# A change to a kernel

A Trainium2 kernel in Tile. Each change is traced through the code before it is run; then its result is given, and at the end why.

## The inputs

From the reference program:

~~~python
D_MODEL = 1024
BATCH = 1
SEQ = 256
DEPTH = 2
N_A_LAYERS = DEPTH // 2
N_B_LAYERS = DEPTH - N_A_LAYERS
EPS = 1e-6
NEG_INF = -1e30
ROPE_THETA = 10000.0
GLA_HEADS = 4
GLA_DK = D_MODEL // (2 * GLA_HEADS)
GLA_DV = D_MODEL // GLA_HEADS
GLA_GATE_RANK = 16
GLA_TAU = 16.0
GLA_CHUNK = 64
GLA_IN = 2 * GLA_HEADS * GLA_DK + 2 * GLA_HEADS * GLA_DV + GLA_GATE_RANK
NSA_HEADS = 16
NSA_KV_HEADS = 4
NSA_GROUP = NSA_HEADS // NSA_KV_HEADS
NSA_HEAD_DIM = D_MODEL // NSA_HEADS
CMP_BLOCK = 32
CMP_STRIDE = 16
CMP_HIDDEN = 4 * NSA_HEAD_DIM
SEL_BLOCK = 64
SEL_TOPK = 16
WINDOW = 512
NSA_QCHUNK = 32
NSA_IN = NSA_HEADS * NSA_HEAD_DIM + 3 * NSA_HEADS
NSA_KV_OUT = 6 * NSA_KV_HEADS * NSA_HEAD_DIM
FORCE_SCORE = 1e4
FFN_DIM = 2816
CONV_WIDTH = 3
gather_blocks = jax.vmap(jax.vmap(lambda blocks, ix: blocks[ix]))
DEPTH_2 = 1
CHUNK = 64
N_META = 16
D_MIX = D_MODEL
M_HEADS = 4
M_HEAD_DIM = (D_MIX // 2) // M_HEADS
M_WIDTH = M_HEADS * M_HEAD_DIM
CONV_W = 4
F_HEADS = 8
def setup_inputs(seed=0):
    out = dict(first_inputs(seed))
    for name, value in second_inputs(seed + 1).items():
        if name != "x":
            out[name + "_2"] = value
    return out
def setup_inputs(seed=0):
    import zlib
    import numpy as np
    out = dict(_drawn_inputs(seed))
    spreads = {}
    factors = {'gla_norm': 3.693,
     'kv_norm': 8.0,
     'cmp_pe_k': 8.0,
     'cmp_pe_v': 6.925,
     'norm_mix_2': 4.118,
     'b_igate_2': 64.0,
     'm_out_norm_2': 21.805,
     'f_q_norm_2': 8.0,
     'f_k_norm_2': 8.0,
     'norm_ffn_2': 22.996}
    for name, (base, spread) in spreads.items():
        noise = np.random.default_rng([zlib.crc32(name.encode()), seed]).standard_normal(out[name].shape)
        drawn = base * np.exp(spread * noise) if base else spread * noise
        out[name] = __import__('jax').numpy.asarray(drawn.astype(out[name].dtype))
    for name, factor in factors.items():
        out[name] = (out[name] * factor).astype(out[name].dtype)
    return out
~~~

## The kernel

This version passes the check below. Parts that the changes do not touch are left out, as marked.

~~~python
from contextlib import ExitStack
import concourse.bass as bass
import concourse.tile as tile
from concourse import mybir
F32 = mybir.dt.float32
F32R = mybir.dt.float32r
BF = mybir.dt.bfloat16
I32 = mybir.dt.int32
U32 = mybir.dt.uint32
AF = mybir.ActivationFunctionType
ALU = mybir.AluOpType
AX = mybir.AxisListType.X
PSUM = bass.MemoryType.PSUM
D = 1024
KT = 8
T = 256
NMETA = 16
L2 = T + NMETA
FF = 2816
NF = FF // 128
EPS = 1e-6
NEG = -1e30
class Pack:
    def __init__(self):
        self.parts, self.at, self.n = [], {}, 0
    def add(self, name, a):
        import numpy as np
        a = np.asarray(a, dtype=np.float32).reshape(128, -1)
        self.at[name] = (self.n, self.n + a.shape[1])
        self.n += a.shape[1]
        self.parts.append(a)
    def array(self):
        import numpy as np
        return np.ascontiguousarray(np.concatenate(self.parts, axis=1))
GAINS = ("gla", "ffn0", "kv", "mix1", "ffn1", "fin", "mix2", "ffn2")
GLA_LEVELS = (64, 32, 16, 8, 4, 2, 1)
MASKED = (16, 8, 4, 2, 1)
def prep(inp):
# ... lines 39 to 41 left out
    def cols(v):
        return v.reshape(-1, 128).T
    def wunits(w):
        k, f = w.shape
        return np.ascontiguousarray(w.reshape(k // 128, 128, f // 128, 128).transpose(2, 1, 0, 3)).reshape(f // 128, 128, k)
    def tunits(w):
        k, f = w.shape
        return np.ascontiguousarray(w.reshape(k // 256, 2, 128, f // 512, 512).transpose(3, 0, 2, 1, 4)).reshape(f // 512 * (k // 256), 128, 1024)
    A = {}
# ... lines 51 to 53 left out
    PS = Pack()
# ... lines 55 to 63 left out
    A["gla_a"] = wunits(np.concatenate([wa, w[:, 512:1024], w[:, 0:512]], axis=1))
    A["gla_b"] = tunits(w[:, 1024:3072])
    A["gla_up"] = g["gla_w_alpha_up"][0]
    A["gla_o"] = tunits(g["gla_w_o"][0])
    PG = Pack()
# ... lines 69 to 87 left out
    PN = Pack()
# ... lines 89 to 91 left out
    PN.add("cos", np.tile(np.cos(ang), (4, 1)))
    PN.add("sin", np.tile(np.sin(ang), (4, 1)))
# ... lines 94 to 100 left out
        PN.add(f"dup{e}", (p == 64 * e + c % 64))
    PN.add("swap", (p == (c + 64) % 128))
    PN.add("causal", np.where(c > p, np.float32(NEG), np.float32(0.0)))
    n = np.arange(16)
    ok = np.stack([(n * 16 + 31 <= t0 + np.arange(128)[:, None]) & (n < 15) for t0 in (0, 128)], axis=1)
    PN.add("cmask", np.where(ok, np.float32(0.0), np.float32(NEG)))
    PN.add("cones", ok.astype(np.float32))
    PN.add("rep", np.where((p < 16) & (c % 16 == p), 1.0, 0.0))
    PN.add("blk", np.broadcast_to((np.arange(8)[None, :] == p // 16), (128, 8)))
    for n in "kv":
        PN.add(f"pe{n}", np.stack([np.concatenate([g[f"cmp_pe_{n}"].reshape(16, 2, 64)[:, par, :].T for par in range(2)])])[0])
    w2 = g["cmp_k_w2"].reshape(2, 128, 1, 64).transpose(1, 0, 2, 3)
    PN.add("w2k", np.concatenate([w2, w2], axis=2))
    PN.add("w2v", g["cmp_v_w2"].reshape(2, 128, 64).transpose(1, 0, 2))
    A["cn"] = PN.array()
    w = g["w_in_2"][0]
    zc = lambda n: z((D, n), w.dtype)
    wg = np.concatenate([w[:, 2048:2052], zc(28), w[:, 2052:2056], zc(28), w[:, 3592:3600], zc(56)], axis=1)
    A["m_w"] = wunits(np.concatenate([wg, w[:, 0:1024]], axis=1))
    A["m_t"] = tunits(np.concatenate([w[:, 2568:3080], w[:, 2056:2568], w[:, 3080:3592], w[:, 1024:2048]], axis=1))
    A["m_o"] = tunits(g["w_out_2"][0])
    A["meta"] = g["meta_tokens_2"]
    A["gains"] = np.stack([g["gla_norm"][0].reshape(-1), g["norm_ffn"][0], g["kv_norm"], g["norm_mix"][1],
                           g["norm_ffn"][1], g["norm_final"], g["norm_mix_2"][0], g["norm_ffn_2"][0]])
    PM = Pack()
    zr = lambda n: z((n,), w.dtype)
    PM.add("bias", np.concatenate([g["b_igate_2"][0], zr(28), g["b_fgate_m_2"][0], zr(28), g["b_fgate_f_2"][0], zr(56)]))
    PM.add("cqk", g["conv_qk_2"][0].reshape(4, 8, 128).transpose(2, 1, 0))
    PM.add("g_m", cols(g["m_out_norm_2"][0]))
    PM.add("g_q", np.concatenate([g["f_q_norm_2"][0]] * 2))
    PM.add("g_k", np.concatenate([g["f_k_norm_2"][0]] * 2))
    sel = z((128, 12), np.float32)
    for h in range(8):
        sel[64 + h, h] = -1.0
    for h in range(4):
        sel[96 + h, 8 + h] = 1.0
    PM.add("sel", sel)
    PM.add("causal", np.where(c > p, np.float32(NEG), np.float32(0.0)))
    PM.add("upper", c >= p)
    A["cm"] = PM.array()
    A["p_q_t"] = tunits(g["peer_query_2"][0][:, :512])
    A["p_q"] = wunits(g["peer_query_2"][0][:, 512:])
    A["p_k"] = np.ascontiguousarray(g["peer_sub_keys_2"][0].reshape(16, 128, 128).transpose(2, 0, 1)).reshape(128, 2048)
    A["p_u"] = wunits(g["peer_u_2"][0].T)
    A["p_v"] = g["peer_v_2"][0].reshape(128, 128, D)
    at = {"cs": PS.at, "c0": P0.at, "cg": PG.at, "cn": PN.at, "cm": PM.at}
    A["x"] = g["x"].reshape(T, D)
    return A, at
class Net:
    RAW, SPL = 4, 4
    TT = ((0, 128), (128, 128))
    TM = ((0, NMETA), (NMETA, 128), (NMETA + 128, 128))
    def __init__(self, tc, A, at, stack):
        self.tc, self.nc, self.A, self.at = tc, tc.nc, A, at
        self.es = stack
        self.k = 0
        self.bg = []
        self.strict = False
        self.ctiles = {}
        self.right = None
        self.wp = self.pool("w")
        self.cp = self.pool("c")
        self.ap = self.pool("act")
        self.pp = stack.enter_context(tc.tile_pool(name="ps", bufs=8, space=PSUM))
        self.ident = self.t(self.cp, [128, 128])
        self.neg = self.t(self.cp, [128, 8])
        self.nc.gpsimd.memset(self.neg, -0.5)
        self.nc.gpsimd.memset(self.ident, 0.0)
        self.nc.gpsimd.affine_select(self.ident, self.ident, pattern=[[-1, 128]], compare_op=ALU.not_equal, fill=1.0, base=0,
                                     channel_multiplier=1)
    def pool(self, name, stack=None, side=None):
        return (stack or self.es).enter_context(self.tc.tile_pool(name=name, bufs=1, side=side, reuse_waits="tile"))
    def t(self, pool, shape, dt=F32, tag=None, bufs=None):
        self.k += 1
        kw = {}
        if tag:
            kw["tag"] = tag
        if bufs:
            kw["bufs"] = bufs
        return pool.tile(shape, dt, name=f"{tag or 'v'}_{self.k}", **kw)
    def ps(self):
        self.k += 1
        return self.pp.tile([128, 512], F32, name=f"ps_{self.k}", tag="ps")
    def consts(self, name, pool):
        n = self.A[name].shape[1]
        t = self.t(pool, [128, n])
        self.nc.scalar.dma_start(t, self.A[name])
        self.ctiles[name] = t
    def cc(self, what, src="c0"):
        a, b = self.at[src][what]
        return self.ctiles[src][:, a:b]
    def tick(self, n=1):
        for _ in range(n):
            while self.bg:
                try:
                    next(self.bg[0])
                    break
                except StopIteration:
                    self.bg.pop(0)
    def drain(self):
        while self.bg:
            self.tick()
    def q(self, ins):
        return self.tc.keep_in_program_order(ins) if self.strict else ins
    def unit(self, ap):
        nc = self.nc
        raw = self.t(self.wp, [128, 1024], F32, tag="raw", bufs=self.RAW)
        nc.sync.dma_start(raw, ap)
        hi = self.t(self.wp, [128, 1024], F32R, tag="whi", bufs=self.SPL)
        self.q(nc.scalar.activation(hi, raw, AF.Copy))
        lo = self.t(self.wp, [128, 1024], F32R, tag="wlo", bufs=self.SPL)
        self.q(nc.vector.tensor_sub(lo, raw, hi.bitcast(F32)))
        return hi, lo
    def split(self, hi, lo, src):
        self.nc.scalar.activation(hi, src, AF.Copy)
        self.nc.vector.tensor_sub(lo, src, hi.bitcast(F32))
    def mm3(self, o, lh, ll, rh, rl, first, last):
        nc = self.nc
        nc.tensor.matmul(o, lh, rh, start=first, stop=False)
        nc.tensor.matmul(o, lh, rl, start=False, stop=False)
        nc.tensor.matmul(o, ll, rh, start=False, stop=last)
    def unit_w(self, ap, xh, xl, n, o):
        hi, lo = self.unit(ap)
        for k in range(KT):
            s = slice(k * 128, (k + 1) * 128)
            self.mm3(o, hi[:, s], lo[:, s], xh[:, k, :n], xl[:, k, :n], k == 0, k == KT - 1)
    def gemm_w(self, units, xh, xl, n, evac, per=1, ticks=1):
        p = None
        for i in range(units.shape[0]):
            if i % per == 0:
                p = self.ps()
            self.unit_w(units[i], xh, xl, n, p[:, (i % per) * n:(i % per) * n + n])
            self.tick(ticks)
            if i % per == per - 1:
                evac(i // per, p)
    def gemm_t(self, units, xh, xl, tt, evac):
        for g in range(units.shape[0] // 4):
            ps = [self.ps() for _ in tt]
            for u in range(4):
                hi, lo = self.unit(units[4 * g + u])
                for j in range(2):
                    k = 2 * u + j
                    s = slice(512 * j, 512 * j + 512)
                    for o, (a, _) in zip(ps, tt):
                        a = slice(a, a + 128)
                        self.mm3(o, xh[:, k, a], xl[:, k, a], hi[:, s], lo[:, s], k == 0, k == KT - 1)
                self.tick()
            evac(g, ps)
    def root(self, pool, v, n, scale):
        r = self.t(pool, [128, n])
        self.nc.gpsimd.tensor_scalar(r, v, scale, EPS, op0=ALU.mult, op1=ALU.add)
        self.nc.gpsimd.tensor_tensor(r, r, self.neg[:, :n], op=ALU.pow)
        return r
    def rstd(self, pool, v, n, scale):
        nc = self.nc
        rows = v.shape[0]
        y = self.t(pool, [rows, n], tag=f"ny{n}", bufs=2)
        q = self.t(pool, [rows, n], tag=f"nq{n}", bufs=2)
        nc.vector.tensor_scalar(v, v, scale, EPS, op0=ALU.mult, op1=ALU.add)
        yi, vi = y.bitcast(I32), v.bitcast(I32)
        nc.vector.tensor_scalar(yi, vi, 1, None, op0=ALU.logical_shift_right)
        nc.vector.tensor_scalar(yi, yi, -1, 1597463007, op0=ALU.mult, op1=ALU.add)
        for _ in range(3):
            nc.vector.tensor_mul(q, y, y)
            nc.vector.scalar_tensor_tensor(q, q, -0.5, v, op0=ALU.mult, op1=ALU.mult)
            nc.vector.scalar_tensor_tensor(y, q, 1.5, y, op0=ALU.add, op1=ALU.mult)
        return y
    def open_right(self, gains, queue=None):
        self.right = ExitStack()
        self.rp = self.pool(f"right{self.k}", self.right, "right")
        self.gains = {}
        for g in gains:
            t = self.gains[g] = self.t(self.rp, [128, D])
            i = GAINS.index(g)
            (queue or self.nc.scalar).dma_start(t, self.A["gains"][i:i + 1].to_broadcast([128, D]))
    def close_right(self):
        self.right.close()
    def xt(self, pool=None, n=T, tag="xt"):
        return [self.t(pool or self.ap, [128, KT, n], F32R, tag=tag + c, bufs=1) for c in "hl"]
    def turn_half(self, xn, hi, lo, k, at):
        p = self.ps()
        for j in range(4):
            self.nc.tensor.transpose(p[:, j * 128:(j + 1) * 128], xn[:, j * 128:(j + 1) * 128], self.ident)
        src = p.rearrange("p (k t) -> p k t", k=4)
        self.split(hi[:, k:k + 4, at:at + 128], lo[:, k:k + 4, at:at + 128], src)
    class Norm:
        def __init__(self, net, x, dests, at=0):
            self.n, self.x, self.dests, self.at = net, x, dests, at
            self.src = x
            self.ss = net.t(net.rp, [128, 4])
            self.xn = {}
        def half(self, t, g):
            return self.x[:, t, g * 512:(g + 1) * 512]
        def square(self, ss, t, g, x):
            sq = self.n.t(self.n.rp, [128, 512], BF, tag="sq", bufs=1)
            self.n.nc.vector.scalar_tensor_tensor(sq, x, 1.0 / D, x, op0=ALU.mult, op1=ALU.mult, accum_out=ss[:, 2 * t + g:2 * t + g + 1])
        def stat(self, t, g):
            self.square(self.ss, t, g, self.half(t, g))
        def pow(self, v):
            r = self.n.t(self.n.rp, [128, 1], tag="nr", bufs=4)
            self.n.nc.gpsimd.tensor_tensor(r, v, self.n.neg[:, 0:1], op=ALU.pow)
            return r
        def root(self, t):
            v = self.n.t(self.n.rp, [128, 1], tag="nv", bufs=4)
            self.n.nc.gpsimd.tensor_scalar(v, self.ss[:, 2 * t:2 * t + 1], self.ss[:, 2 * t + 1:2 * t + 2], EPS, op0=ALU.add, op1=ALU.add)
            return self.pow(v)
        def scale(self, t, i):
            for g in range(2):
                c = slice(g * 512, (g + 1) * 512)
                xn = self.xn[t, g, i] = self.n.t(self.n.rp, [128, 512], tag="xn", bufs=3)
                self.n.nc.vector.scalar_tensor_tensor(xn, self.src[:, t, c], self.rs[t], self.n.gains[self.dests[i][0]][:, c],
                                                      op0=ALU.mult, op1=ALU.mult)
        rs = {}
        def start(self, t):
            self.rs = {**self.rs, t: self.root(t)}
            self.scale(t, 0)
        def turn(self, t, g, i=0):
            _, hi, lo = self.dests[i]
            self.n.turn_half(self.xn[t, g, i], hi, lo, 4 * g, self.at + t * 128)
        def second(self):
            for t in range(2):
                self.scale(t, 1)
                yield
                for g in range(2):
                    self.turn(t, g, 1)
                    yield
    class Norm2(Norm):
        def __init__(self, net, x, dests, at):
            super().__init__(net, x, dests, at)
            self.s2 = net.t(net.rp, [128, 4])
            self.src = net.t(net.rp, [128, 2, D])
        def square(self, ss, t, g, x):
            sq = self.n.t(self.n.rp, [128, 512], BF, tag="sq", bufs=1)
            self.n.nc.scalar.activation(sq, x, AF.Square, scale=1.0 / 32.0, accum_out=ss[:, 2 * t + g:2 * t + g + 1])
        def stat(self, t, g):
            c = slice(g * 512, (g + 1) * 512)
            self.n.nc.vector.tensor_mul(self.src[:, t, c], self.half(t, g), self.n.gains["fin"][:, c])
            self.square(self.ss, t, g, self.half(t, g))
            self.square(self.s2, t, g, self.src[:, t, c])
        def root(self, t):
            nc = self.n.nc
            r = self.r = super().root(t)
            v = self.n.t(self.n.rp, [128, 1], tag="nv", bufs=4)
            nc.gpsimd.tensor_scalar(v, self.s2[:, 2 * t:2 * t + 1], self.s2[:, 2 * t + 1:2 * t + 2], r, op0=ALU.add, op1=ALU.mult)
            nc.gpsimd.tensor_scalar(v, v, r, EPS, op0=ALU.mult, op1=ALU.add)
            r2 = self.pow(v)
            nc.gpsimd.tensor_mul(r2, r2, r)
            return r2
        def start(self, t):
            super().start(t)
            self.n.nc.scalar.activation(self.x[:, t], self.src[:, t], AF.Copy, scale=self.r)
    def add_half(self, nrm, t, g, p):
        h = nrm.half(t, g)
        self.nc.vector.tensor_add(h, p, h)
        nrm.stat(t, g)
    class Residual:
        def __init__(self, net, units, xh, xl):
            self.n, self.units, self.xh, self.xl = net, units, xh, xl
            self.ps = None
            self.done = 0
        def prod(self, ps, t, u, un):
            hi, lo = un
            for j in range(2):
                k, s = 2 * u + j, slice(512 * j, 512 * j + 512)
                a = slice(t * 128, t * 128 + 128)
                self.n.mm3(ps[t], self.xh[:, k, a], self.xl[:, k, a], hi[:, s], lo[:, s], k == 0, k == KT - 1)
        def step(self):
            if not self.ps:
                self.ps = [self.n.ps() for _ in range(2)]
            un = self.n.unit(self.units[self.done])
            for t in range(2):
                self.prod(self.ps, t, self.done, un)
            self.done += 1
        def finish(self, nrm, lead):
            n = self.n
            while self.done < 4:
                self.step()
                n.tick()
            for t in range(2):
                n.add_half(nrm, t, 0, self.ps[t])
            ps = [n.ps() for _ in range(2)]
            un = []
            for u in range(4):
                un.append(n.unit(self.units[4 + u]))
                self.prod(ps, 0, u, un[u])
            n.add_half(nrm, 0, 1, ps[0])
# ... lines 387 to 397 left out
            nrm.turn(1, 1)
    def lead(self, units, xh, xl, tt, un=()):
        un = [*un, *(self.unit(units[u]) for u in range(len(un), 4))]
        ps = [self.ps() for _ in tt]
        def prod(i):
            a = slice(tt[i][0], tt[i][0] + 128)
            for u in range(4):
                for j in range(2):
                    k, s = 2 * u + j, slice(512 * j, 512 * j + 512)
                    self.mm3(ps[i], xh[:, k, a], xl[:, k, a], un[u][0][:, s], un[u][1][:, s], k == 0, k == KT - 1)
        for i in range(len(tt) - 1):
            prod(i)
        def rest():
            prod(len(tt) - 1)
            return ps
        return rest
    def across(self, pool, ps):
        nc = self.nc
        u = [self.t(pool, [128, 512], tag="ac", bufs=2) for _ in range(2)]
        for t in range(2):
            nc.scalar.activation(u[t], ps[t], AF.Copy)
        yield
        for i in range(2):
            p = self.ps()
            for j in range(2):
                for t in range(2):
                    nc.tensor.transpose(p[:, j * T + t * 128:j * T + t * 128 + 128], u[t][:, (2 * i + j) * 128:(2 * i + j + 1) * 128], self.ident)
            yield p
    def begin(self):
# ... lines 427 to 429 left out
        self.xh, self.xl = self.xt(n=L2)
# ... lines 431 to 433 left out
        def load(t, g):
            nc.sync.dma_start(x[:, t, g * 512:(g + 1) * 512], self.A["x"][t * 128:(t + 1) * 128, g * 512:(g + 1) * 512])
        def turn(t, g):
            p = self.ps()
            for j in range(4):
                nc.tensor.transpose(p[:, j * 128:(j + 1) * 128], x[:, t, (4 * g + j) * 128:(4 * g + j + 1) * 128], self.ident)
            part = [(p[:, j * 128:(j + 1) * 128], self.cc("g0", "cs")[:, 4 * g + j:4 * g + j + 1], 4 * g + j) for j in range(4)]
            o = slice(t * 128, t * 128 + 128)
            for s, gk, k in part:
                self.q(nc.scalar.activation(hi[:, k, o], s, AF.Copy, scale=gk))
            for s, gk, k in part:
                self.q(nc.vector.scalar_tensor_tensor(lo[:, k, o], s, gk, hi[:, k, o].bitcast(F32), op0=ALU.mult, op1=ALU.subtract))
        self.strict = True
        load(0, 0)
        self.consts("cs", self.cp)
        un.append(self.unit(self.A["gla_b"][0]))
        load(0, 1)
        turn(0, 0)
        un.append(self.unit(self.A["gla_b"][1]))
        load(1, 0)
        turn(0, 1)
        un.append(self.unit(self.A["gla_b"][2]))
        load(1, 1)
        self.rest = self.lead(self.A["gla_b"], hi, lo, self.TT, un)
        for g in range(2):
            turn(1, g)
# ... lines 460 to 482 left out
    def gla(self):
        nc = self.nc
        with ExitStack() as es:
# ... lines 486 to 494 left out
            aT = self.t(sp, [16, T])
            att = self.t(sp, [128, 8, 128])
            attx = self.t(sp, [128, 4, 128])
            ones = self.t(sp, [128, T])
            nc.gpsimd.memset(att, 0.0)
            nc.gpsimd.memset(ones, 1.0)
            ba = self.cc("b_alpha", "cs")
            levels = (128, 64, 32) + MASKED
            E = {}
            bf = b.rearrange("p h t -> p (h t)")
            kf = qk[:, 0].rearrange("p h t -> p (h t)")
            qf = qk[:, 1].rearrange("p h t -> p (h t)")
            def view(a, m):
                return a.rearrange("p (n u m) -> p n u m", u=2, m=m)
            def decays():
                z = self.t(sp, [128, 4, T])
                mn = self.t(sp, [128, 4, T])
                for h2 in range(2):
                    pz = self.ps()
                    for j in range(2):
                        h = 2 * h2 + j
                        zs = pz[:, j * T:(j + 1) * T]
                        nc.tensor.matmul(zs, up[:, h * 128:(h + 1) * 128], aT, start=True, stop=True)
                        nc.scalar.activation(z[:, h], zs, AF.Abs, bias=ba[:, h:h + 1])
                        nc.vector.tensor_scalar(mn[:, h], zs, ba[:, h:h + 1], 0.0, op0=ALU.add, op1=ALU.min)
                nc.scalar.activation(z, z, AF.Exp, scale=-1.0)
                nc.scalar.activation(z, z, AF.Ln, bias=1.0)
                nc.vector.tensor_sub(z, mn, z)
                for h in range(4):
                    nc.vector.tensor_tensor_scan(b[:, h], ones, z[:, h], 0.0, op0=ALU.mult, op1=ALU.add)
                yield
                for m in levels[:4]:
                    decay(m)
                    yield
            def decay(m):
                n = 512 // m
                e = E[m] = self.t(sp, [128, 1024])
                ev, bv = view(e, m), view(bf, m)
                r = bv[:, :, 0, m - 1:m].to_broadcast([128, n, m])
                nc.vector.tensor_sub(ev[:, :, 0], r, bv[:, :, 0])
                nc.vector.tensor_sub(ev[:, :, 1], bv[:, :, 1], r)
                nc.scalar.activation(e, e, AF.Exp, scale=1.0 / 16.0)
            def evac_a(i, p):
                if i == 0:
                    nc.vector.tensor_mul(aT, p[:16, :T], self.rw[:16])
                    self.bg.append(decays())
                    return
                w, h = divmod(i - 1, 4)
                nc.vector.scalar_tensor_tensor(qk[:, w, h], p[:, :T], 128.0 ** -0.5 if w else 1.0, self.rw, op0=ALU.mult, op1=ALU.mult)
            v = self.t(sp, [128, 2, D])
            rg = self.t(sp, [128, 2, D])
            def evac_b(g, ps):
                for t in range(2):
                    s = slice((g % 2) * 512, (g % 2) * 512 + 512)
                    to, fn = (v, AF.Copy) if g < 2 else (rg, AF.Silu)
                    nc.scalar.activation(to[:, t, s], ps[t], fn, scale=self.rs[:, t:t + 1])
            evac_b(0, self.rest())
            self.gemm_w(self.A["gla_a"], xh, xl, T, evac_a)
            self.close_right()
            self.open_right(["ffn0"])
            self.drain()
            on = self.t(sp, [128, 2, D])
            oh, ol = self.xt(sp)
            ss = self.t(sp, [128, 8])
            def products(m):
                if m == 0:
                    kk, qq = qk[:, 0], qk[:, 1]
                else:
                    kk = qq = E[m].rearrange("p (h t) -> p h t", h=4)
                if m == 128:
                    p = self.ps()
                    for h in range(4):
                        nc.tensor.matmul(p[:, h * 128:(h + 1) * 128], kk[:, h, :128], kk[:, h, 128:], start=True, stop=True)
                    nc.scalar.activation(attx.rearrange("p h t -> p (h t)"), p, AF.Copy)
                elif m >= 32:
                    p = self.ps()
                    for t in range(2):
                        for h in range(4):
                            i = t * 4 + h
                            for j in range(64 // m):
                                s = t * 128 + 64 * j
                                nc.tensor.matmul(p[64 * j:64 * j + m, i * m:(i + 1) * m], kk[:, h, s:s + m], kk[:, h, s + m:s + 2 * m],
                                                 start=True, stop=True)
                    for j in range(64 // m):
                        a = 64 * j
                        nc.scalar.activation(att[a:a + m, :, a + m:a + 2 * m], p[a:a + m, :8 * m].rearrange("p (i t) -> p i t", i=8), AF.Copy)
                else:
                    mask = self.cc(f"m{m}", "cg") if m else self.ident
                    for t in range(2):
                        p = self.ps()
                        for h in range(4):
                            s = slice(t * 128, t * 128 + 128)
                            nc.tensor.matmul(p[:, h * 128:(h + 1) * 128], kk[:, h, s], qq[:, h, s], start=True, stop=True)
                        nc.vector.copy_predicated(att[:, t * 4:t * 4 + 4], mask[:, None, :].bitcast(U32).to_broadcast([128, 4, 128]),
                                                  p.rearrange("p (h t) -> p h t", h=4))
            def attention():
                prev = None
                for i, m in enumerate(levels + (0,)):
                    if i + 4 < len(levels):
                        decay(levels[i + 4])
                    if m:
                        ev = view(E[m], m)
                        nc.gpsimd.tensor_mul(ev[:, :, 0], ev[:, :, 0], view(kf, m)[:, :, 0])
                        nc.gpsimd.tensor_mul(ev[:, :, 1], ev[:, :, 1], view(qf, m)[:, :, 1])
                    if prev is not None:
                        products(prev)
                    prev = m
                    yield
                products(0)
                yield
                po = {}
                for t in range(2):
                    for h2 in range(2):
                        p = po[t, h2] = self.ps()
                        for j in range(2):
                            h = 2 * h2 + j
                            o = p[:, j * 256:(j + 1) * 256]
                            if t:
                                nc.tensor.matmul(o, attx[:, h], v[:, 0, h * 256:(h + 1) * 256], start=True, stop=False)
                            nc.tensor.matmul(o, att[:, t * 4 + h], v[:, t, h * 256:(h + 1) * 256], start=not t, stop=True)
                            sq = self.t(sp, [128, 256], tag="sq", bufs=2)
                            nc.scalar.activation(sq, o, AF.Square, accum_out=ss[:, t * 4 + h:t * 4 + h + 1])
                    yield
                r = self.root(sp, ss, 8, 1.0 / 256)
                for t in range(2):
                    for h in range(4):
                        s = slice(h * 256, (h + 1) * 256)
                        nc.vector.scalar_tensor_tensor(on[:, t, s], po[t, h // 2][:, (h % 2) * 256:(h % 2 + 1) * 256], r[:, t * 4 + h:t * 4 + h + 1],
                                                       gg[:, s], op0=ALU.mult, op1=ALU.mult)
                    yield
                for t in range(2):
                    nc.vector.tensor_mul(on[:, t, :512], on[:, t, :512], rg[:, t, :512])
                    self.turn_half(on[:, t, :512], oh, ol, 0, t * 128)
                    yield
            self.bg.append(attention())
            self.gemm_t(self.A["gla_b"][4:], xh, xl, self.TT, lambda g, ps: evac_b(g + 1, ps))
            self.drain()
            for t in range(2):
                nc.vector.tensor_mul(on[:, t, 512:], on[:, t, 512:], rg[:, t, 512:])
                self.turn_half(on[:, t, 512:], oh, ol, 4, t * 128)
            nrm = self.Norm(self, self.x, [("ffn0", self.xh, self.xl)])
            self.Residual(self, self.A["gla_o"], oh, ol).finish(nrm, (self.A["up0_t"], self.xh, self.xl, self.TT))
    def ffn(self, l, after, lead):
        nc = self.nc
        with ExitStack() as es:
            sp = self.pool(f"ffn{l}", es)
            gh = self.t(sp, [128, NF, T], F32R)
            gl = self.t(sp, [128, NF, T], F32R)
            cw = self.cc(f"conv{l}").rearrange("p (f u j) -> p f u j", u=2, j=4)
            def evac(i, p):
                u = self.t(sp, [128, 2, T], tag="u", bufs=3)
                for j in range(2):
                    w = cw[:, i, j]
                    o, s = u[:, j], p[:, j * T:(j + 1) * T]
                    nc.scalar.activation(o, s, AF.Identity, bias=w[:, 3:4], scale=w[:, 2:3])
                    nc.vector.scalar_tensor_tensor(o[:, 1:], s[:, :T - 1], w[:, 1:2], o[:, 1:], op0=ALU.mult, op1=ALU.add)
                    nc.vector.scalar_tensor_tensor(o[:, 2:], s[:, :T - 2], w[:, 0:1], o[:, 2:], op0=ALU.mult, op1=ALU.add)
                sg = self.t(sp, [128, T], tag="sg", bufs=3)
                nc.scalar.activation(sg, u[:, 0], AF.Silu)
                nc.vector.tensor_mul(sg, sg, u[:, 1])
                self.split(gh[:, i], gl[:, i], sg)
            ps = self.rest()
            def first():
                i = 0
                for p in self.across(sp, ps):
                    if p:
                        evac(i, p)
                        i += 1
                    yield
            self.bg.append(first())
            self.close_right()
            nrm = after()
            self.gemm_w(self.A[f"up{l}"], self.xh, self.xl, T, lambda i, p: evac(i + 2, p), per=2)
            nrm = nrm()
            ps = [[self.ps() for _ in range(2)] for _ in range(2)]
            def prod(f, t, g):
                hi, lo = un[f]
                s, w = slice(t * 128, t * 128 + 128), slice(512 * g, 512 * g + 512)
                self.mm3(ps[t][g], gh[:, f, s], gl[:, f, s], hi[:, w], lo[:, w], f == 0, f == NF - 1)
            un = {}
            LAST = 4
            for f in range(NF - LAST):
                un[f] = self.unit(self.A[f"dn{l}"][f])
                if l == 0 and f % 2:
                    self.load_w1(f // 2)
                for t in range(2):
                    for g in range(2):
                        prod(f, t, g)
                self.tick()
            last = range(NF - LAST, NF)
            for f in last:
                un[f] = self.unit(self.A[f"dn{l}"][f])
                prod(f, 0, 0)
            self.add_half(nrm, 0, 0, ps[0][0])
            for f in last:
                prod(f, 0, 1)
            self.add_half(nrm, 0, 1, ps[0][1])
            nrm.start(0)
            for f in last:
                prod(f, 1, 0)
            self.add_half(nrm, 1, 0, ps[1][0])
            nrm.turn(0, 0)
            prod(last[0], 1, 1)
            prod(last[1], 1, 1)
            nrm.turn(0, 1)
            prod(last[2], 1, 1)
            prod(last[3], 1, 1)
            self.add_half(nrm, 1, 1, ps[1][1])
            nrm.start(1)
            self.rest = lead()
            nrm.turn(1, 0)
            nrm.turn(1, 1)
            self.nrm = nrm
    def load_w1(self, i):
        if i < 8:
            n, i = "kv"[i // 4], i % 4
            w = self.w1[n, i] = self.t(self.rp, [128, 4, 256])
            self.nc.sync.dma_start(w, self.A[f"cw1{n}"][:, 4 * i:4 * i + 4])
    def before_nsa(self):
        self.open_right(["kv", "mix1"])
        self.consts("cn", self.kp)
        self.kh, self.kl = self.xt(self.rp, tag="kt")
        self.w1 = {}
        return lambda: self.Norm(self, self.x, [("kv", self.kh, self.kl), ("mix1", self.xh, self.xl)])
    def nsa(self):
        nc = self.nc
        cn = lambda n: self.cc(n, "cn")
        with ExitStack() as es:
            sp = self.pool("nsa", es)
            w1 = self.w1
            bcm = self.t(sp, [128, 128], BF)
            bid = self.t(sp, [128, 128], BF)
            nc.gpsimd.tensor_copy(bcm, cn("causal"))
            nc.gpsimd.tensor_copy(bid, self.ident)
            xh, xl, kh, kl = self.xh, self.xl, self.kh, self.kl
            kc = self.t(sp, [128, 2, 2, 16])
            vc = self.t(sp, [16, 256])
            vblk = self.t(sp, [128, 8, 2, 64])
            nc.gpsimd.memset(kc, 0.0)
            nc.gpsimd.memset(vc, 0.0)
            ks = self.t(sp, [128, 2, 2, 2, T], F32R)
            qT = self.t(sp, [128, 8, T])
            vs = self.t(sp, [128, 2, 512])
            gt = self.t(sp, [128, 2, 48])
            mm = lambda o, l, rr, first=False, last=False: nc.tensor.matmul(o, l, rr, start=first, stop=last, skip_group_check=True)
            moves = self.t(sp, [128, 3, 128], F32R)
            nc.vector.tensor_copy(moves.rearrange("p m c -> p (m c)"), self.ctiles["cn"][:, self.at["cn"]["dup0"][0]:self.at["cn"]["swap"][1]])
            def rope(raw):
                c, s = (cn(n)[:, None, :].to_broadcast([128, 2, T]) for n in ("cos", "sin"))
                p = self.ps()
                nc.tensor.matmul(p, cn("rot"), raw.rearrange("p j t -> p (j t)"), start=True, stop=True)
                o = self.t(sp, [128, 2, T], tag="rp", bufs=1)
                u = self.t(sp, [128, 2, T], tag="ru", bufs=1)
                nc.gpsimd.tensor_mul(o, raw, c)
                nc.vector.tensor_mul(u, p.rearrange("p (j t) -> p j t", j=2), s)
                nc.vector.tensor_add(o, o, u)
                return o
            LOW, HIGH = slice(0, 64), slice(64, 128)
            def rope_k(br, raw):
                yield
                o = rope(raw)
                yield
                lo = self.t(sp, [128, 2, T], F32R, tag="qm", bufs=1)
                for par, r in enumerate((LOW, HIGH)):
                    hi = ks[r, par, :, br]
                    nc.scalar.activation(hi, o[r], AF.Copy)
                    nc.vector.tensor_sub(lo[r], o[r], hi.bitcast(F32))
                yield
                p = self.ps()
                nc.tensor.matmul(p, moves[:, 2], lo.rearrange("p j t -> p (j t)"), start=True, stop=True)
                for par, r in enumerate((HIGH, LOW)):
                    nc.scalar.activation(ks[r, par, :, br], p[r].rearrange("p (j t) -> p j t", j=2), AF.Copy)
                yield
            QS, QL = {}, {}
# ... lines 769 to 843 left out
            def evac_kv(i, p):
                if i < 2:
                    self.bg.insert(0, spread("kv"[i], p))
                    self.bg.append(compress("kv"[i]))
                else:
                    raw = self.t(sp, [128, 2, T], tag="kraw", bufs=2)
                    nc.scalar.activation(raw.rearrange("p j t -> p (j t)"), p, AF.Copy)
                    self.bg.insert(0, rope_k(i - 2, raw))
# ... lines 852 to 855 left out
            self.bg.append(sec)
            self.gemm_w(self.A["kv_a"], kh, kl, T, evac_kv, per=2, ticks=3)
            for _ in sec:
                pass
            p = self.ps()
            self.unit_w(self.A["nsa_q"][0], xh, xl, T, p[:, :T])
            def gates(p):
                e = self.t(sp, [48, T])
                nc.scalar.activation(e, p[:48, :T], AF.Exp, scale=-1.0)
                yield
                p = self.ps()
                for t in range(2):
                    nc.tensor.transpose(p[:, t * 48:(t + 1) * 48], e[:, t * 128:(t + 1) * 128], self.ident[:48, :48])
                gf = gt.rearrange("p t c -> p (t c)")
                nc.vector.tensor_scalar(gf, p[:, :96], 1.0, None, op0=ALU.add)
                nc.vector.reciprocal(gf, gf)
                yield
            self.bg.insert(0, gates(p))
            def comp(j):
# ... lines 875 to 890 left out
                flat = sc.rearrange("p t h n -> p (t h) n")
                mk = lambda n: cn(n).rearrange("p (t n) -> p t n", t=2)[:, :, None].to_broadcast(full)
                mb = m[:, :, None].to_broadcast([128, 16, 16])
                nc.vector.tensor_add(sc, p[:, :256].rearrange("p (t h n) -> p t h n", t=2, h=8), mk("cmask"))
# ... lines 895 to 912 left out
            def scores(h):
# ... lines 914 to 918 left out
                for o, t, n in ((b1, 1, T), (b0, 0, 128)):
                    o = o[:, :2 * n].rearrange("p (u k) -> p u k", u=2)
                    tt = slice(128 * t, 128 * t + 128)
                    mm(o, hi[:, tt], ks[:, par, j, :, :n], True)
                    mm(o, lo[:, tt], ks[r, par, j, :, :n])
                    mm(o[:, :, n - 128:], bid, bcm[:, None, :].to_broadcast([128, 2, 128]), last=True)
                m = self.t(s2, [128, 2, 2], tag="sm", bufs=3)
# ... lines 926 to 957 left out
            def values(f):
# ... lines 959 to 969 left out
                u = self.t(s2, [128, 2, 2, 2, 64], tag="ou", bufs=2)
                fl = lambda a: a.rearrange("p t u h d -> p (t u h) d")
                nc.vector.tensor_mul(fl(u), fl(po), SC.pop(f).rearrange("p t u h -> p (t u h)")[:, :, None].to_broadcast([128, 8, 64]))
                o = PO[f] = self.t(s2, [128, 2, 128], tag="os", bufs=2)
                nc.gpsimd.tensor_add(o.rearrange("p t (h d) -> p t h d", h=2), u[:, :, 0], u[:, :, 1])
            def outs(f):
                o = PO.pop(f)
                p = self.ps()[:, :T]
                mm(p, vblk[:, f].rearrange("p u d -> p (u d)"), pcT[:, f // 4], True)
                for t in range(2):
                    mm(p[:, t * 128:(t + 1) * 128], o[:, t], self.ident, last=True)
                self.split(oh[:, f], ol[:, f], p)
            def heads():
                LA = 1
# ... lines 984 to 1001 left out
            def query(f):
                i, j = divmod(f, 2)
                if j == 0:
                    qp[i] = self.ps()
                self.unit_w(qu[f], xh, xl, T, qp[i][:, j * T:(j + 1) * T])
                if j:
                    q = qT[:, 2 * i:2 * i + 2]
                    nc.scalar.activation(q.rearrange("p j t -> p (j t)"), qp.pop(i), AF.Copy, scale=0.125)
            rq = [rope_q(i) for i in range(4)]
            def run(g, n=1):
                for _ in range(n):
                    next(g, None)
            for f in range(4):
                query(f)
                self.tick(2)
                if f == 1:
                    run(rq[0])
# ... lines 1019 to 1022 left out
            while xs:
                self.tick()
            self.close_right()
            self.open_right(["ffn1"])
# ... lines 1027 to 1034 left out
            run(rq[1])
            self.tick(2)
            run(hg, 2)
            query(5)
            run(rq[1])
            run(rq[2])
            self.tick(2)
            run(hg, 2)
            self.tick(2)
            query(6)
            self.tick()
            run(hg, 2)
            query(7)
            run(rq[2])
            run(rq[3])
            self.tick()
            run(hg, 2)
            run(rq[2])
            for h in range(4, 16):
                self.tick()
                run(hg, 2)
                if h in (4, 6):
# ... lines 1057 to 1059 left out
            nrm = self.Norm(self, self.x, [("ffn1", self.xh, self.xl)])
            res.finish(nrm, (self.A["up1_t"], self.xh, self.xl, self.TT))
    def before_mix2(self):
        nc = self.nc
# ... lines 1064 to 1066 left out
        def make():
            ss = self.t(self.rp, [NMETA, 1])
            sq = self.t(self.rp, [NMETA, D])
            nc.scalar.activation(sq, meta, AF.Square, accum_out=ss)
            r = self.rstd(self.rp, ss, 1, 1.0 / D)
            nc.vector.scalar_tensor_tensor(sq, meta, r, self.gains["mix2"][:NMETA], op0=ALU.mult, op1=ALU.mult)
            p = self.ps()
            for k in range(KT):
                nc.tensor.transpose(p[:, k * NMETA:(k + 1) * NMETA], sq[:, k * 128:(k + 1) * 128], self.ident[:NMETA, :NMETA])
            self.split(self.xh[:, :, :NMETA], self.xl[:, :, :NMETA], p[:, :KT * NMETA].rearrange("p (k t) -> p k t", k=KT))
            return self.Norm2(self, self.x, [("mix2", self.xh, self.xl)], NMETA)
        return make
    def mix2(self):
        nc = self.nc
        cm = lambda n: self.cc(n, "cm")
        with ExitStack() as es:
            sp = self.pool("mix2", es)
# ... lines 1084 to 1093 left out
            TM = self.TM
            G = self.t(sp, [128, L2])
# ... lines 1096 to 1108 left out
            E = [self.t(sp, [128, 4, T]) for _ in range(3)]
            STEPS = ((NMETA, 0), (128, 0), (128, 128))
# ... lines 1111 to 1164 left out
            def evac_w(i, p):
# ... lines 1166 to 1176 left out
                nc.scalar.activation(mT[:, i], o, AF.Silu)
            def head_norm(ps, tt, dst, gain):
                n = len(tt)
                ss = self.t(sp, [128, n, 8])
                for i, p in enumerate(ps):
# ... lines 1182 to 1192 left out
                o = 0
                for f, (a, m) in zip(fs, tt):
                    q = self.ps()
                    for j in range(4):
# ... lines 1197 to 1204 left out
                yield
            mm = lambda o, l, rr, first=False, last=False: nc.tensor.matmul(o, l, rr, start=first, stop=last, skip_group_check=True)
            FP, FT, FO = {}, {}, {}
            def fox(h):
# ... lines 1209 to 1258 left out
            def foxes():
                for h in range(10):
                    if h < 8:
                        fox(h)
                    if 2 <= h:
                        fox_v(h - 2)
                    if 1 <= h < 9:
                        fox_t(h - 1)
                    yield
# ... lines 1268 to 1312 left out
            def evac_fv(g, ps):
                for i in range(3):
                    nc.scalar.activation(fv[:, i], ps[i], AF.Copy)
            def evac_mv(g, ps):
                for i in range(3):
                    nc.scalar.activation(mv[:, i, :, :128], ps[i].rearrange("p (h d) -> p h d", h=4), AF.Copy)
            def evac_mo(g, ps):
                for i in range(2):
                    nc.scalar.activation(so[:, i], ps[i], AF.Exp, scale=-1.0)
                    nc.vector.tensor_scalar(so[:, i], so[:, i], 1.0, None, op0=ALU.add)
                    nc.vector.reciprocal(so[:, i], so[:, i])
            bg = self.bg
            bg.append(head_norm(self.rest(), TM, fkT, None))
            self.gemm_w(self.A["m_w"][0:1], xh, xl, L2, evac_w)
            self.gemm_t(self.A["m_t"][4:8], xh, xl, TM[1:], lambda g, ps: bg.append(head_norm(ps, TM[1:], fqT, gqk)))
            self.gemm_w(self.A["m_w"][1:], xh, xl, L2, lambda i, p: evac_w(i + 1, p))
            self.gemm_t(self.A["m_t"][16:20], xh, xl, TM[1:], evac_mo)
            bg.append(weights())
            self.gemm_t(self.A["m_t"][12:16], xh, xl, TM, evac_mv)
            self.drain()
            bg.append(mlstm())
            self.gemm_t(self.A["m_t"][8:12], xh, xl, TM, evac_fv)
            self.close_right()
            self.open_right(["ffn2"])
            res = self.Residual(self, self.A["m_o"], yh, yl)
            fx = foxes()
            for i, _ in enumerate(fx):
                self.tick()
                if i in (2, 5, 7, 9):
                    res.step()
            self.drain()
            nrm = self.Norm(self, self.x, [("ffn2", self.xh, self.xl)])
            res.finish(nrm, (self.A["p_q_t"], self.xh, self.xl, self.TT))
    def peer(self, out):
        nc = self.nc
        NB = 16
        x, xh, xl = self.x, self.xh, self.xl
        with ExitStack() as es:
# ... lines 1351 to 1357 left out
            H = {}
            def hq(q):
                if q not in H:
                    H[q] = self.t(hb if q == 2 else hp, [128, 32, T], tag="H", bufs=1 if q == 2 else 2)
                return H[q]
            def u_pair(c):
                p = self.ps()
                for j in range(2):
                    self.unit_w(self.A["p_u"][2 * c + j], xh, xl, T, p[:, j * T:(j + 1) * T])
                    self.tick()
                q, i = divmod(2 * c, 32)
                nc.scalar.activation(hq(q)[:, i:i + 2].rearrange("p i t -> p (i t)"), p, AF.Gelu)
            ys = {}
            VL = 4
            def v_prod(c, un, w, t, g):
                s, d = slice(t * 128, t * 128 + 128), slice(512 * g, 512 * g + 512)
                self.mm3(ys[t, g], w[0][:, s], w[1][:, s], un[0][:, d], un[1][:, d], c == 0, c == 127)
            def v_load(c, bufs=2):
                un = self.unit(self.A["p_v"][c])
                if not ys:
                    for t in range(2):
                        for g in range(2):
                            ys[t, g] = self.ps()
                w = [self.t(sp, [128, T], F32R, tag="W" + k, bufs=VL) for k in "hl"]
                self.split(*w, H[c // 32][:, c % 32])
                return un, w
            def v_chunk(c):
                un, w = v_load(c)
                for t in range(2):
                    for g in range(2):
                        v_prod(c, un, w, t, g)
            def gates(half):
                nn = 64
                full = [128, nn, NB]
                def rows(b):
                    ts = slice(b * NB, (b + 1) * NB)
                    eq = self.t(op, full, BF, tag="eq", bufs=1)
                    B = self.t(op, [128, 128, NB], BF, tag="B", bufs=2)
                    nc.vector.tensor_tensor(eq, i128[:, half * nn:(half + 1) * nn], iT[:, None, ts].to_broadcast(full), op=ALU.is_equal)
                    Ap = []
                    for i in (1, 2, 0):
                        a = self.t(op, full, BF, tag=f"A{i}", bufs=2)
                        (nc.gpsimd if i else nc.vector).tensor_mul(a, eq, gTs[i][:, None, ts].to_broadcast(full))
                        Ap.append(a)
                    nc.vector.tensor_tensor(B, i128, jT[:, None, ts].to_broadcast([128, 128, NB]), op=ALU.is_equal)
                    return B, Ap
# ... lines 1404 to 1420 left out
            with ExitStack() as es2:
# ... lines 1422 to 1431 left out
                def top16(v, ix, src, n):
                    nc.vector.max(v[:, 0:8], src)
                    nc.vector.max_index(ix[:, 0:8], v[:, 0:8], src)
                    rest = self.t(kp, [128, n], tag=f"rest{n}", bufs=2)
                    nc.vector.match_replace(rest, v[:, 0:8], src, -3.0e38)
                    nc.vector.max(v[:, 8:16], rest)
                    nc.vector.max_index(ix[:, 8:16], v[:, 8:16], rest)
# ... lines 1439 to 1514 left out
                def first():
                    h = 0
                    for p in self.across(kp, ps):
                        if p:
                            for p2 in range(2):
                                q = qT[h, p2] = self.t(kp, [128, T], tag="qT", bufs=4)
                                nc.scalar.activation(q, p[:, p2 * T:(p2 + 1) * T], AF.Copy)
                            h += 1
                        yield
                ps = self.rest()
                self.bg.append(first())
                for h in range(8):
                    if h >= 2:
                        for p2 in range(2):
# ... lines 1529 to 1531 left out
                            nc.scalar.activation(q, p[:, :T], AF.Copy)
                            self.tick()
                    if h == 7:
                        self.close_right()
# ... lines 1536 to 1545 left out
            def gated(half):
                g = gates(half)
                next(g)
                self.bg.append(g)
# ... lines 1550 to 1559 left out
            for c in range(32, 64):
                v_chunk(c)
                self.tick()
            self.drain()
            for c in range(64, 128 - VL):
# ... lines 1565 to 1574 left out
def tile_network(tc, A, at, out):
    with ExitStack() as es:
        n = Net(tc, A, at, es)
        n.begin()
        n.gla()
        with ExitStack() as es2:
            n.kp = n.pool("nsac", es2)
            n.ffn(0, n.before_nsa, lambda: n.lead(A["kv_b"], n.kh, n.kl, n.TT))
            n.nsa()
        n.ffn(1, n.before_mix2, lambda: n.lead(A["m_t"], n.xh, n.xl, n.TM))
        n.mix2()
        n.peer(out)
def kernel(**inputs):
# ... lines 1588 to 1593 left out
    A = {k[3:]: nc.dram_tensor(k, v.shape, mybir.dt.from_np(v.dtype), kind="ExternalInput").ap() for k, v in arrays.items()}
    out = nc.dram_tensor("out_x", (T, D), F32, kind="ExternalOutput").ap()
# ... lines 1596 to 1600 left out
~~~

## The check

Each version is built for the chip and then run in the instruction-level simulator with its race detector on. The run must end, and the outputs must be finite and agree with the reference within bounds. A version can fail by a data race, a semaphore race, a deadlock, NaN or inf, wrong values, a read of memory that it has not written, or a refusal by the build. The simulator fills memory that was never written with NaN and refuses most reads of bytes that still belong to an earlier tile. Tile gives a tile its slot at its first write; tiles of one tag take their slots in the order in which the code first writes them, while other ready work may be reordered; a deadlock over slots is found when the kernel is built.

## Change 1, to the kernel above

~~~diff
--- before.py
+++ after.py
@@ -233,7 +233,7 @@
             self.tick(ticks)
             if i % per == per - 1:
                 evac(i // per, p)
-    def gemm_t(self, units, xh, xl, tt, evac):
+    def gemm_t(self, units, xh, xl, tt, evac, ticks=1):
         for g in range(units.shape[0] // 4):
             ps = [self.ps() for _ in tt]
             for u in range(4):
@@ -244,7 +244,7 @@
                     for o, (a, _) in zip(ps, tt):
                         a = slice(a, a + 128)
                         self.mm3(o, xh[:, k, a], xl[:, k, a], hi[:, s], lo[:, s], k == 0, k == KT - 1)
-                self.tick()
+                self.tick(ticks)
             evac(g, ps)
     def root(self, pool, v, n, scale):
         r = self.t(pool, [128, n])
@@ -627,7 +627,7 @@
                     self.turn_half(on[:, t, :512], oh, ol, 0, t * 128)
                     yield
             self.bg.append(attention())
-            self.gemm_t(self.A["gla_b"][4:], xh, xl, self.TT, lambda g, ps: evac_b(g + 1, ps))
+            self.gemm_t(self.A["gla_b"][4:], xh, xl, self.TT, lambda g, ps: evac_b(g + 1, ps), 2)
             self.drain()
             for t in range(2):
                 nc.vector.tensor_mul(on[:, t, 512:], on[:, t, 512:], rg[:, t, 512:])
~~~

### Trace

1. The diff, hunk by hunk.
   - Hunk 1: `gemm_t` gains a parameter `ticks=1`. It touches no buffer.
   - Hunk 2: `self.tick()` after each unit becomes `self.tick(ticks)`. It changes how many steps of the background generator are issued between units.
   - Hunk 3: the call over `gla_b[4:]` in `gla` passes 2. It touches the interleaving of `attention()` (tiles `att`, `attx`, `v`, `rg`, `on`, `oh`, `ol`, PSUM tag `ps`) with `evac_b(1..3)`.

2. Do other callers move? The calls in `mix2` pass five arguments, so `ticks` is 1 and `self.tick(1)` runs one pass of `for _ in range(n)`. That equals the old `self.tick()`. Closed by the default value.

3. Length of the changed loop. `gla_b` is `tunits(w[:, 1024:3072])`: 2048 columns, 1024 rows, so 2048/512 × 1024/256 = 16 units. `gla_b[4:]` has 12 units, hence 3 groups of 4. With `ticks` 2, group 0 issues ticks 1 to 8, group 1 ticks 9 to 16, group 2 ticks 17 to 24. `evac(g, ps)` stands after the unit loop, so `evac_b(1)` follows tick 8, `evac_b(2)` follows tick 16 and `evac_b(3)` follows tick 24.

4. What is at the head of `bg` then? `self.drain()` runs before `on` is made, and `self.bg.append(attention())` is the only append before the call. So tick k is exactly the k-th resumption of `attention()`.

5. Yields of `attention()`. `levels` is (128, 64, 32, 16, 8, 4, 2, 1), and with `(0,)` the first loop has 9 trips: ticks 1 to 9. `products(0)` is tick 10. The `po` loop is tick 11 (t=0) and tick 12 (t=1). `root` plus the scaling of t=0 is tick 13, and t=1 is tick 14. The last loop, `nc.vector.tensor_mul(on[:, t, :512], on[:, t, :512], rg[:, t, :512])` with `turn_half`, is tick 15 (t=0) and tick 16 (t=1).

6. Are the values of `v` there at tick 11? `evac_b(0, self.rest())` writes `v[:, t, 0:512]` before the loop. `evac_b(1)` has g=1 < 2 and `(g % 2) * 512` = 512, so it writes `v[:, t, 512:1024]` after tick 8. Ticks 11 and 12 read both halves later in the code, so Tile sees a read after a write. That suspicion closes.

7. Is the exponential data `E[m]` in time? `decay(levels[i + 4])` is issued four trips ahead inside the same generator, and `decays()` made the first four before the drain. The order inside the generator does not depend on the tick rate.

8. Is `rg[:, t, :512]` in time at tick 15? In `evac_b` the choice is `(v, AF.Copy) if g < 2 else (rg, AF.Silu)`. The columns 0 to 511 of `rg` are written with g=2, that is by `evac_b(2)`, which step 3 puts after tick 16. Ticks 15 and 16 run after the fourth unit of group 1, before the `evac(g, ps)` line of that group. Both multiplications are therefore traced ahead of the write.

9. Does anything else write `rg` earlier? `rg = self.t(sp, [128, 2, D])` is made just above `evac_b`, and no memset names it; `att` and `ones` are the only ones cleared in the printed lines there. The only writer is `evac_b` with g of 2 or 3. At tick 15 the tile has had no write at all.

10. Could Tile's dependency tracking repair that? It orders accesses by the order in which they are traced, so the later Silu becomes a write after a read, not the producer. With the old rate, tick 8 preceded `evac_b(2)`; the loop ended at tick 12, and ticks 15 and 16 came from `self.drain()`, after all of `rg` was written.

11. PSUM at the new rate: group 1 holds 2 tiles and `po` 4, 6 of 8 banks, and `turn_half` takes a seventh. No circular wait shows. The later `on[:, t, 512:]` multiplication stays after the drain, so `evac_b(3)` precedes it.

12. Weighing. The fault of step 8 lies in trace order, so it holds on every schedule: VectorE reads 512 columns of `rg` per partition that nothing has written. NaN in the outputs would only be a consequence of that read. The expected failure is a read of never-written memory, in `gla`, at the first `rg` multiplication.

Verdict before the run: it reads memory that it has not written, or goes out of bounds (chance of passing: 2 in 100).

### Result

The version read memory that it had not written, or went out of bounds.

~~~text
RuntimeError: Attempt to read data for sbuf tensor v_43_222 (id: 42) accessed memory that's uninitialized
~~~

## Trying a fix

Steps 8 and 9 found this fault; the unwritten SBUF tensor v_43_222 is likely `rg`, though left-out lines prevent counting its number. The repair must put both `rg[:, t, :512]` reads after `evac_b(2)`: two empty yields move ticks 15 and 16 to 17 and 18, keeping the doubled rate.

~~~diff
--- before.py
+++ after.py
@@ -623,4 +623,6 @@
                                                        gg[:, s], op0=ALU.mult, op1=ALU.mult)
                     yield
+                for _ in range(2):
+                    yield
                 for t in range(2):
                     nc.vector.tensor_mul(on[:, t, :512], on[:, t, :512], rg[:, t, :512])
~~~

`evac_b(2)` follows tick 16 and the multiplications now run at ticks 17 and 18, inside group 2, so the first half of `rg` is written. The second half is still read after the drain. The four `po` tiles have their last readers by tick 14, before group 2 takes two banks, so no circular wait shows. The main risk left is a second fault hidden by the first, in unprinted lines or slot order; it looks small. Chance of passing: 93 in 100.

The patched version passed the check.

The pass confirms that moving the two gating multiplications behind `evac_b(2)` cures the fault; the patched version was not run on a chip. It does not prove that v_43_222 is `rg`, a name the try called likely because of left-out lines. Ticks 15 and 16 now issue nothing, so the gating is traced two ticks later than the change had it. The margin is a fixed count: another tick rate would need it recounted.

## Why change 1 failed

The deciding rule comes from the code and the Tile model: dependencies follow the order in which accesses are written, so a later Silu cannot feed an earlier multiplication. Before the change, the 12 ticks of the loop ended short of the gating, and `self.drain()` issued it after every `evac_b`.

A chip (not run) would be harmed: VectorE would gate with whatever bytes lay there.

The trace in hindsight. The forecast before the change was run was right, and by the true cause. Step 8 decided it, on the counts of steps 3 and 5. Recounted, these hold, as does step 10's account of the old rate.

The failing run settles that a read of unwritten SBUF was met and that no build refusal or slot deadlock preceded it, which supports step 11. The pass of the patched version, which moves only the gating and what follows it in `attention()`, supports the reading that the unwritten tile was `rg`, though neither run names it. No step rested on left-out lines.

To carry over. When a change alters how often a background generator is stepped inside a loop, number its yields and set each read against the loop's evacuation that writes the tile; Tile orders accesses as they are issued and does not move a write that is issued later ahead of the read.
